# A change to a kernel

A Trainium2 kernel in Tile for eight cores. Each change is traced through the code before it is run; then its result is given, and at the end why.

## The reference

~~~python
import math
import jax, jax.numpy as jnp
from jax import lax
import numpy as np
D_MODEL = 1024
BATCH = 1
SEQ = 512
DEPTH = 1
ATTN_HEADS = 8
ATTN_HEAD_DIM = 64
ATTN_WIDTH = ATTN_HEADS * ATTN_HEAD_DIM
GMLP_GROUPS = 8
GMLP_GROUP_DIM = 64
GMLP_WIDTH = GMLP_GROUPS * GMLP_GROUP_DIM
MIX_WIDTH = ATTN_WIDTH + GMLP_WIDTH
IN_COLS = 3 * ATTN_WIDTH + 2 * GMLP_WIDTH
Q_BLOCK = 128
GMLP_CHUNK = 128
PEER_HEADS = 8
PEER_N_KEYS = 128
PEER_N_EXPERTS = PEER_N_KEYS * PEER_N_KEYS
PEER_QUERY_DIM = 256
PEER_HALF = PEER_QUERY_DIM // 2
PEER_TOPK = 16
PEER_TOKEN_BLOCK = 128
PLE_DIM = 256
LN_EPS = 1e-5
DEEPNORM_ALPHA = (2.0 * DEPTH) ** 0.25
DEEPNORM_BETA = (8.0 * DEPTH) ** -0.25
kernel_name = "hybrid_sb_attn_gmlp_peer_deepnorm"
def layer_norm(x, g, b):
    xf = x.astype(jnp.float32)
    mu = jnp.mean(xf, axis=-1, keepdims=True)
    var = jnp.mean(jnp.square(xf - mu), axis=-1, keepdims=True)
    y = (xf - mu) * lax.rsqrt(var + LN_EPS)
    return (y * g.astype(jnp.float32) + b.astype(jnp.float32)).astype(x.dtype)
def rms_norm(x, g):
    xf = x.astype(jnp.float32)
    y = xf * lax.rsqrt(jnp.mean(jnp.square(xf), axis=-1, keepdims=True) + LN_EPS)
    return (y * g.astype(jnp.float32)).astype(x.dtype)
def stick_breaking_attention(q, k, v):
    B, S, H, dh = q.shape
    nb = S // Q_BLOCK
    qh = q.transpose(0, 2, 1, 3)
    kh = k.transpose(0, 2, 1, 3)
    vh = v.transpose(0, 2, 1, 3)
    q_blocks = qh.reshape(B, H, nb, Q_BLOCK, dh).transpose(2, 0, 1, 3, 4)
    starts = jnp.arange(nb, dtype=jnp.int32) * Q_BLOCK
    scale = 1.0 / math.sqrt(dh)
    s_idx = jnp.arange(S, dtype=jnp.int32)
    def block(args):
        qb, start = args
        z = jnp.einsum('bhtd,bhsd->bhts', qb, kh).astype(jnp.float32) * scale
        t_idx = start + jnp.arange(Q_BLOCK, dtype=jnp.int32)
        mask = s_idx[None, :] < t_idx[:, None]
        log_beta = jax.nn.log_sigmoid(z)
        log_1m_beta = jnp.where(mask, jax.nn.log_sigmoid(-z), 0.0)
        suffix = lax.cumsum(log_1m_beta, axis=3, reverse=True) - log_1m_beta
        a = jnp.where(mask, jnp.exp(log_beta + suffix), 0.0)
        return jnp.einsum('bhts,bhsd->bhtd', a.astype(vh.dtype), vh)
    out = lax.map(block, (q_blocks, starts))
    return out.transpose(1, 0, 3, 2, 4).reshape(B, S, H * dh)
def gmlp_spatial_gating(u, v, vn_g, vn_b, w_s, b_s):
    B, S, _ = v.shape
    nc = S // GMLP_CHUNK
    v = layer_norm(v, vn_g, vn_b)
    vc = v.reshape(B, nc, GMLP_CHUNK, GMLP_GROUPS, GMLP_GROUP_DIM)
    causal = jnp.tril(jnp.ones((GMLP_CHUNK, GMLP_CHUNK), dtype=w_s.dtype))
    mixed = jnp.einsum('gts,bcsgd->bctgd', w_s * causal[None], vc)
    mixed = mixed + b_s.T[None, None, :, :, None]
    return u * mixed.reshape(B, S, GMLP_WIDTH)
def peer(x, w_q, sub_keys, u_tab, v_tab):
    B, S, D = x.shape
    q = (x @ w_q).reshape(B, S, PEER_HEADS, 2, PEER_HALF)
    scores = jnp.einsum('bshpk,hpnk->bshpn', q, sub_keys).astype(jnp.float32)
    s1, i1 = lax.top_k(scores[:, :, :, 0, :], PEER_TOPK)
    s2, i2 = lax.top_k(scores[:, :, :, 1, :], PEER_TOPK)
    cand = (s1[..., :, None] + s2[..., None, :]).reshape(B, S, PEER_HEADS, PEER_TOPK * PEER_TOPK)
    top_s, top_c = lax.top_k(cand, PEER_TOPK)
    ia = top_c // PEER_TOPK
    ib = top_c % PEER_TOPK
    ids = (jnp.take_along_axis(i1, ia, axis=-1) * PEER_N_KEYS
           + jnp.take_along_axis(i2, ib, axis=-1))
    gates = jax.nn.softmax(top_s, axis=-1).astype(x.dtype)
    T = B * S
    nblk = T // PEER_TOKEN_BLOCK
    xt = x.reshape(nblk, PEER_TOKEN_BLOCK, D)
    idt = ids.reshape(nblk, PEER_TOKEN_BLOCK, PEER_HEADS, PEER_TOPK)
    gt = gates.reshape(nblk, PEER_TOKEN_BLOCK, PEER_HEADS, PEER_TOPK)
    def block(args):
        xb, idb, gb = args
        ue = jnp.take(u_tab, idb, axis=0)
        h = jnp.einsum('thkd,td->thk', ue, xb)
        act = gb * jax.nn.gelu(h, approximate=False)
        ve = jnp.take(v_tab, idb, axis=0)
        return jnp.einsum('thk,thkd->td', act, ve)
    out = lax.map(block, (xt, idt, gt))
    return out.reshape(B, S, D)
def setup_float32(seed: int = 0) -> dict:
    key = jax.random.key(0)
    ks = jax.random.split(key, 24)
    f32 = jnp.float32
    n = lambda k, shape, s: jax.random.normal(k, shape, f32) * s
    L = DEPTH
    return {
        "x": n(ks[0], (BATCH, SEQ, D_MODEL), 1.0),
        "p": n(ks[1], (DEPTH, BATCH, SEQ, PLE_DIM), 1.0),
        "w_in": n(ks[2], (L, D_MODEL, IN_COLS), D_MODEL ** -0.5),
        "attn_out_g": 1.0 + n(ks[3], (L, ATTN_WIDTH), 0.05),
        "gmlp_vn_g": 1.0 + n(ks[4], (L, GMLP_WIDTH), 0.05),
        "gmlp_vn_b": n(ks[5], (L, GMLP_WIDTH), 0.02),
        "gmlp_ws": n(ks[6], (L, GMLP_GROUPS, GMLP_CHUNK, GMLP_CHUNK), GMLP_CHUNK ** -0.5),
        "gmlp_bs": 1.0 + n(ks[7], (L, GMLP_GROUPS, GMLP_CHUNK), 0.1),
        "gmlp_out_g": 1.0 + n(ks[8], (L, GMLP_WIDTH), 0.05),
        "w_out": n(ks[9], (L, MIX_WIDTH, D_MODEL), MIX_WIDTH ** -0.5 * DEEPNORM_BETA),
        "ln1_g": 1.0 + n(ks[10], (L, D_MODEL), 0.05),
        "ln1_b": n(ks[11], (L, D_MODEL), 0.02),
        "peer_wq": n(ks[12], (L, D_MODEL, PEER_HEADS * PEER_QUERY_DIM), D_MODEL ** -0.5),
        "peer_subkeys": n(ks[13], (L, PEER_HEADS, 2, PEER_N_KEYS, PEER_HALF), PEER_HALF ** -0.5),
        "peer_u": n(ks[14], (L, PEER_N_EXPERTS, D_MODEL), D_MODEL ** -0.5),
        "peer_v": n(ks[15], (L, PEER_N_EXPERTS, D_MODEL), DEEPNORM_BETA),
        "ln2_g": 1.0 + n(ks[16], (L, D_MODEL), 0.05),
        "ln2_b": n(ks[17], (L, D_MODEL), 0.02),
        "ple_wproj": n(ks[18], (L, PLE_DIM, D_MODEL), PLE_DIM ** -0.5 * DEEPNORM_BETA),
        "ple_wgate": n(ks[19], (L, D_MODEL, D_MODEL), D_MODEL ** -0.5),
        "ple_bgate": n(ks[20], (L, D_MODEL), 0.02),
        "ln3_g": 1.0 + n(ks[21], (L, D_MODEL), 0.05),
        "ln3_b": n(ks[22], (L, D_MODEL), 0.02),
    }
def reference_float32(x, p, w_in, attn_out_g, gmlp_vn_g, gmlp_vn_b, gmlp_ws, gmlp_bs, gmlp_out_g, w_out,
              ln1_g, ln1_b, peer_wq, peer_subkeys, peer_u, peer_v, ln2_g, ln2_b,
              ple_wproj, ple_wgate, ple_bgate, ln3_g, ln3_b):
    B, S, D = x.shape
    for i in range(DEPTH):
        h = x @ w_in[i]
        q, k, v, gu, gv = jnp.split(
            h, [ATTN_WIDTH, 2 * ATTN_WIDTH, 3 * ATTN_WIDTH, 3 * ATTN_WIDTH + GMLP_WIDTH], axis=-1)
        hs = (B, S, ATTN_HEADS, ATTN_HEAD_DIM)
        attn = stick_breaking_attention(q.reshape(hs), k.reshape(hs), v.reshape(hs))
        attn = rms_norm(attn, attn_out_g[i])
        gm = gmlp_spatial_gating(jax.nn.gelu(gu, approximate=False), jax.nn.gelu(gv, approximate=False),
                                 gmlp_vn_g[i], gmlp_vn_b[i], gmlp_ws[i], gmlp_bs[i])
        gm = rms_norm(gm, gmlp_out_g[i])
        mix = jnp.concatenate([attn, gm], axis=-1) @ w_out[i]
        x = layer_norm(DEEPNORM_ALPHA * x + mix, ln1_g[i], ln1_b[i])
        ffn = peer(x, peer_wq[i], peer_subkeys[i], peer_u[i], peer_v[i])
        x = layer_norm(DEEPNORM_ALPHA * x + ffn, ln2_g[i], ln2_b[i])
        gate = jax.nn.sigmoid(x @ ple_wgate[i] + ple_bgate[i])
        ple = gate * (p[i] @ ple_wproj[i])
        x = layer_norm(DEEPNORM_ALPHA * x + ple, ln3_g[i], ln3_b[i])
    return x
_drawn_inputs = setup_float32
def setup_float32(seed=0):
    import zlib
    import numpy as np
    out = dict(_drawn_inputs(seed))
    spreads = {}
    factors = {'gmlp_vn_b': 3.793, 'ln2_b': 2.969, 'ple_bgate': 29.207, 'ln3_b': 2.835}
    for name, (base, spread) in spreads.items():
        noise = np.random.default_rng([zlib.crc32(name.encode()), seed]).standard_normal(out[name].shape)
        drawn = base * np.exp(spread * noise) if base else spread * noise
        out[name] = __import__('jax').numpy.asarray(drawn.astype(out[name].dtype))
    for name, factor in factors.items():
        out[name] = (out[name] * factor).astype(out[name].dtype)
    return out
def setup_inputs():
    return {k: jnp.asarray(v).astype(jnp.bfloat16) for k, v in setup_float32(0).items()}
def reference(**inputs):
    out = reference_float32(**{k: v.astype(jnp.float32) for k, v in inputs.items()})
    return jax.tree.map(lambda v: v.astype(jnp.bfloat16), out)
~~~

## The kernel

This version passes the check below. Parts that the changes do not touch are left out, as marked.

~~~python
from concourse import mybir
import concourse.bass as bass
BF = mybir.dt.bfloat16
F32 = mybir.dt.float32
F16 = mybir.dt.float16
I32 = mybir.dt.int32
ALU = mybir.AluOpType
ACT = mybir.ActivationFunctionType
RG = [list(range(8))]
CORES = ("core_a", "core_b", "hbm")
ALPHA = 2.0 ** 0.25
EPS = 1e-5
# ... lines 13 to 31 left out
def _body(tc, nc, ins, out, pid, sb, ps):
    def T(shape, dt, name, **kw):
        return sb.tile(shape, dt, name=name, **kw)
    def P(shape, dt, name, tag, bufs):
        return ps.tile(shape, dt, name=name, tag=tag, bufs=bufs)
    def Z(shape, name, dt=F32):
        return P(shape, dt, name, "z", 4)
    def M(shape, name, dt=F32):
        return P(shape, dt, name, "m", 2)
    def TP(shape, name, dt=BF):
        return P(shape, dt, name, "tp", 2)
    dma = nc.sync.dma_start
    from concourse.masks import make_identity
    idb = T([128, 128], BF, "idb")
# ... lines 46 to 49 left out
    xf = T([128, 4, 1024], BF, "xf", tag="Fr")
    xs = ins["x"][0]
    win = T([128, 8, 8, 64], BF, "win", tag="or")
    w3 = ins["w_in"][0].rearrange("(k p) c -> p k c", p=128)
    def load_x(tt):
        dma(out=xf[:, tt, :], in_=xs[tt * 128:tt * 128 + 128, :])
    def load_win(slot, seg):
        dma(out=win[:, :, slot, :], in_=w3[:, :, bass.ds(pid * 64 + seg * 512, 64)])
# ... lines 58 to 66 left out
    wor = T([128, 8, 1024], BF, "wor", tag="wor")
# ... lines 68 to 76 left out
    vw = [T([128, 8, 1024], BF, f"vw{i}") for i in range(2)]
# ... lines 78 to 87 left out
    bsr = T([1, 128], BF, "bsr")
# ... lines 89 to 94 left out
        for dh in range(2):
            dma(out=x_nat[dh * 64:dh * 64 + 64, :], in_=xs[bass.ds(pid * 64, 64), dh * 512:dh * 512 + 512])
        dma(out=skn[:], in_=ins["peer_subkeys"][0, 0].rearrange("p n k -> n p k"))
# ... lines 98 to 102 left out
    rows = {}
    def load_rows(names):
        for nm, tag in names:
# ... lines 106 to 110 left out
        for nm, tag in names:
# ... lines 112 to 126 left out
    onesel = T([128, 1], BF, "onesel")
    nc.gpsimd.memset(onesel[:], 1.0 / 512)
    ones1 = T([1, 64], BF, "ones1")
    nc.gpsimd.memset(ones1[:], 1.0)
    epst = T([128, 1], F32, "epst")
# ... lines 132 to 140 left out
    iorep = T([128, 128, 16], F16, "iorep", tag="iorep")
    idh = T([128, 128], F16, "idh")
    nc.vector.tensor_copy(idh[:], idb[:])
    pairm = T([128, 128], F32, "pairm")
    for h in range(2):
        sl = slice(h * 64, h * 64 + 64)
        for c in range(2):
            nc.vector.tensor_scalar(out=pairm[sl, c * 64:c * 64 + 64], in0=idb[sl, sl], scalar1=1.0 / 1024, scalar2=None, op0=ALU.mult)
    pair4 = T([128, 128], F32, "pair4")
    for c in range(4):
        sl = slice(c * 32, c * 32 + 32)
# ... lines 152 to 157 stand in the diff
    mixa = T([128, 8, 64], F16, "mixa")
    x1A = [T([128, 8, 4, 64], F16, f"x1A{i}") for i in range(2)]
    keyr = T([64, 8, 48], F16, "keyr")
    with tc.collective(replica_groups=RG, shared_outs=[t[:] for t in [stall, mixg, mixa] + x1A + [keyr]], sems=6) as cc:
        sems = list(cc.sems)
        def send(dst, src, **kw):
            s = sems.pop(0)
            inc = cc.remote_dma_broadcast_einops(dst, src, remote_sem=s, **kw)
            return lambda: cc.wait_inc(s, inc, acquire=[dst])
        pw = M([128, 512], "pw")
# ... lines 168 to 182 stand in the diff
                nc.tensor.matmul(pd[:], warm[:, 0:128], warm[:], start=True, stop=True)
        psA = Z([128, 512], "psA")
        psB = Z([64, 512], "psB")
        for k in range(8):
            nc.tensor.matmul(psA[:], win[:, k, 0:2, :], xT[:, k, :], start=k == 0, stop=k == 7)
        for k in range(8):
            nc.tensor.matmul(psB[:], win[:, k, 2, :], xT[:, k, :], start=k == 0, stop=k == 7)
        gv = T([128, 4, 64], F16, "gv", tag="gv")
        nc.scalar.activation(gv[:], psV[:, :, 64:128], ACT.Gelu)
        vh = T([128, 4, 64], F16, "vh", tag="vh")
        nc.vector.tensor_copy(vh[:], psV[:, :, 0:64])
        gu = T([128, 512], F16, "gu", tag="fs2")
# ... lines 195 to 197 left out
        gsq = T([128, 4, 64], F32, "gsq", tag="e0")
        nc.vector.tensor_mul(gsq[:], gv[:], gv[:])
        nc.vector.tensor_reduce(out=gst[:, :, 0], in_=gv[:], axis=mybir.AxisListType.X, op=ALU.add)
        nc.vector.tensor_reduce(out=gst[:, :, 1], in_=gsq[:], axis=mybir.AxisListType.X, op=ALU.add)
        nc.vector.tensor_scalar(out=qT[0:64], in0=psA[0:64, :], scalar1=0.125, scalar2=None, op0=ALU.mult)
        nc.scalar.activation(gu[64:128, :], psA[64:128, :], ACT.Gelu)
        nc.scalar.preload_act_table(ACT.Softplus)
# ... lines 205 to 211 stand in the diff
        nc.tensor.transpose(pws[:], wsn[:], idb[:])
        pgo = TP([128, 8], "pgo")
        nc.tensor.transpose(pgo[:], gbo[:], idb[0:8, 0:8])
        for half in (1, 0):
            nc.vector.tensor_copy(kT[0:64, half * 256:half * 256 + 256], psB[:, half * 256:half * 256 + 256])
        zt = [None] * 4
        sp = T([128, 4, 512], F16, "sp", tag="gr2")
        for j in (3, 2, 1, 0):
            w = 512 - 128 * j
            z = Z([128, w], f"z{j}")
            nc.tensor.matmul(z[:], kT[0:64, j * 128:j * 128 + 128], qT[0:64, j * 128:], start=True, stop=False, skip_group_check=True)
            nc.tensor.matmul(z[:, 0:128], idb[:], zneg[:], start=False, stop=True, skip_group_check=True)
            zt[j] = z
            nc.scalar.activation(sp[:, j, 0:w], z[:], ACT.Softplus)
        nc.scalar.preload_act_table_set("natural_log_exp_and_others")
# ... lines 227 to 233 stand in the diff
        gmv = T([128, 4, 2], F32, "gmv")
        nc.vector.tensor_scalar(out=gmv[:], in0=gtot[:], scalar1=1.0 / 512, scalar2=None, op0=ALU.mult)
# ... lines 236 to 241 stand in the diff
        nc.vector.tensor_copy(goT[:], pgo[:])
        fold_wos(0, 8)
# ... lines 244 to 250 stand in the diff
        vlh = T([128, 4, 64], F16, "vlh", tag="vlh")
        nc.vector.tensor_add(vlh[:], vln[:], vnb[:].unsqueeze(1).to_broadcast([128, 4, 64]))
        aT = T([128, 4, 512], F16, "aT", tag="gr3")
        psO = M([64, 512], "psO")
        nc.tensor.matmul(psO[:], warm[:, 0:64], warm[:], start=True, stop=False, skip_group_check=True)
        for i in (3, 2, 1, 0):
            w = 512 - 128 * i
            for j in range(3, i - 1, -1):
                wj = 512 - 128 * j
                off = (j - i) * 128
                nc.tensor.matmul(zt[i][:, off:off + wj], (ntri if i == j else none_)[:], sp[:, j, 0:wj], start=False, stop=j == i, skip_group_check=True)
            nc.scalar.activation(aT[:, i, 0:w], zt[i][:], ACT.Exp)
        for i in (3, 2, 1, 0):
            c0 = i * 128
            nc.tensor.matmul(psO[:, c0:], vh[:, i, :], aT[:, i, 0:512 - c0], start=False, stop=i == 0, skip_group_check=True)
        mixO = T([64, 512], F16, "mixO", tag="mixO")
# ... lines 267 to 278 stand in the diff
        psk = TP([128, 2, 128], "psk")
        for pp in range(2):
            nc.tensor.transpose(psk[:, pp, :], skn[:, pp, :], idb[:])
        skT = T([128, 2, 128], BF, "skT", tag="skT")
        nc.vector.tensor_copy(skT[:], psk[:])
        pqs = []
        wqT = T([128, 2, 8, 128], BF, "wqT", tag="oa0")
        for pp in range(2):
            pq = TP([128, 8, 128], "pq")
            for k in range(8):
                nc.tensor.transpose(pq[:, k, :], wqn[:, k, pp * 128:pp * 128 + 128], idb[:])
            pqs.append(pq)
        nc.vector.tensor_copy(wqT[:, 0], pqs[0][:])
        nc.scalar.copy(wqT[:, 1], pqs[1][:])
        pgb = TP([128, 32], "pgb")
        nc.tensor.transpose(pgb[:], gb[:], idb[0:32, 0:32])
        gbT = T([128, 32], F32, "gbT")
# ... lines 296 to 301 stand in the diff
                nc.tensor.transpose(pu[:, k, :], un[a // 8][:, a % 8, k * 128:k * 128 + 128], idb[:])
            return pu
        def ft_ev(a, pu, eng):
            (nc.vector.tensor_copy if eng == 0 else nc.scalar.copy)(un[a // 8][:, a % 8, :], pu[:].rearrange("p k b -> p (k b)"))
# ... lines 306 to 373 stand in the diff
            for c in range(2):
                for dh in range(2):
                    k = dh * 4 + i * 2 + c
                    g, b = gbT[:, k:k + 1], gbT[:, 8 + k:9 + k]
                    if i == 0:
                        nc.vector.tensor_scalar(out=x1T[i][:, 2 * dh + c, :], in0=ptx[i][:, c, dh], scalar1=g, scalar2=b, op0=ALU.mult, op1=ALU.add)
                    else:
                        nc.scalar.activation(x1T[i][:, 2 * dh + c, :], ptx[i][:, c, dh], ACT.Identity, bias=b, scale=g)
            rx.append(send(x1A[i][:], x1T[i][:], repeat="R p c t -> S p R c t"))
# ... lines 383 to 399 stand in the diff
        x1n = T([128, 512], F32, "x1n", tag="yy2")
        nc.gpsimd.tensor_tensor(out=x1n[:], in0=z1[:], in1=rows["ln1_g"][:], op=ALU.mult)
        nc.gpsimd.tensor_tensor(out=x1n[:], in0=x1n[:], in1=rows["ln1_b"][:], op=ALU.add)
        for a in range(16):
            dma(out=vw[a // 8][:, a % 8, :], in_=v3[:, a, :])
        wgt = T([128, 8, 1024], BF, "wgt", tag="wor")
# ... lines 406 to 409 left out
        bgr = T([1, 1024], BF, "bgr", tag="tg")
        dma(out=bgr[:], in_=ins["ple_bgate"][:, :])
        pn = T([64, 256], BF, "pn")
        dma(out=pn[:], in_=ins["p"][0, 0])
        wpj = T([128, 2, 1024], BF, "wpj", tag="iorep")
        dma(out=wpj[:], in_=ins["ple_wproj"][0].rearrange("(k p) c -> p k c", p=128))
        gh = T([128, 16, 8, 64], F16, "gh", tag="gh")
        def hstep(a):
            ph = Z([128, 512], "ph")
            for k in KORD:
                xa, sl = xk(k)
# ... lines 421 to 423 left out
        for tt in range(4):
            for k in KORD:
                xa, sl = xk(k)
# ... lines 427 to 431 left out
        for tt in range(4):
# ... lines 433 to 457 left out
        for i0, ni, nj in groups:
            for dst, s1, s2, op in ((cand, v1[:], top[:, :, 1, :], ALU.add), (code, ia[:], ib[:], ALU.bitwise_or)):
                nc.vector.tensor_tensor(
                    out=dst[:, :, o:o + ni * nj].rearrange("p h (i j) -> p h i j", i=ni),
                    in0=s1[:, :, i0:i0 + ni].unsqueeze(3).to_broadcast([128, 4, ni, nj]),
                    in1=s2[:, :, 0:nj].unsqueeze(2).to_broadcast([128, 4, ni, nj]), op=op)
            o += ni * nj
        gexp = T([128, 4, NC_], F32, "gexp", tag="x_nat")
        nc.scalar.activation(gexp[:], cand[:], ACT.Exp)
# ... lines 467 to 473 stand in the diff
            for p0 in (0, 2):
                for tt in (p0, p0 + 1):
                    nc.vector.max(out=dst[:, tt, 0:8], in_=src[:, tt])
                for tt in (p0, p0 + 1):
                    nc.vector.match_replace(out=tmp[:, tt], in_to_replace=dst[:, tt, 0:8], in_values=src[:, tt], imm_value=imm)
                for tt in (p0, p0 + 1):
                    nc.vector.max(out=dst[:, tt, 8:16], in_=tmp[:, tt])
# ... lines 481 to 500 left out
        for u in range(2):
            sl = slice(u * 64, u * 64 + 64)
            nc.vector.tensor_copy(keys[:, :, u, 0:2, :], abi[sl])
            nc.vector.tensor_mul(keys[:, :, u, 2, :], graw[sl], gz[sl].unsqueeze(2).to_broadcast([64, 4, 16]))
        rkey = send(keyr[:], keys[:].rearrange("p u w v k -> p (u w) (v k)"), rearrange="R q S f -> S q R f")
        rkey()
    Gr01 = T([128, 2, 8, 16, 16], F16, "Gr01", tag="gr01")
# ... lines 508 to 516 stand in the diff
            nc.tensor.transpose(pkt[:, v, :], kv[:, v].rearrange("p r k -> p (r k)"), idh[0:64, 0:64])
        kT3 = T([128, 3, 64], F16, "kT3")
        nc.vector.tensor_copy(kT3[:], pkt[:])
        hstep(7)
        hstep(8)
        rG = []
        for tt in range(4):
            oa = T([128, 128, 16], F16, "oa", tag=f"oa{tt % 2}")
# ... lines 525 to 529 left out
            nc.vector.tensor_tensor(out=oa[:], in0=oa[:], in1=bc(2), op=ALU.mult)
            gs = T([128, 8, 16, 16], F16, "gs", tag="ga", bufs=2)
            for q in range(4):
                pg = (TP if q % 2 == 0 else M)([128, 4, 128], "pg", F32)
                for t in range(4):
                    nc.tensor.matmul(pg[:, t, :], ob[:, :, q * 4 + t], oa[:, :, q * 4 + t], start=True, stop=True)
                nc.scalar.copy(gs[:].rearrange("p s a t -> p (s a) t")[:, :, q * 4:q * 4 + 4], pg[:].rearrange("p t a -> p a t"))
# ... lines 537 to 542 stand in the diff
            rG[tt]()
            at = T([128, 16, 8, 16], F16, "at", tag="ga", bufs=2)
            grv = Gr[tt].rearrange("p r a t -> p a r t")
            for hf in range(2):
                sl = slice(hf * 8, hf * 8 + 8)
                nc.vector.tensor_tensor(out=at[:, sl], in0=gh[:, sl, :, tt * 16:tt * 16 + 16], in1=grv[:, sl], op=ALU.mult)
# ... lines 549 to 565 stand in the diff
                nc.tensor.transpose(ppT[:, k, :], pn[:, k * 128:k * 128 + 128], idb[0:64, 0:64])
            pT = T([128, 2, 64], BF, "pT")
            nc.vector.tensor_copy(pT[:], ppT[:])
            return pT
        def wproj2(pT):
            pps = M([128, 2, 256], "pps")
            for h in range(2):
                for k in range(2):
                    for c in range(4):
                        nc.tensor.matmul(pps[c * 32:c * 32 + 32, h, :], pT[:, k, h * 32:h * 32 + 32], wpj[:, k, c * 256:c * 256 + 256], start=k == 0, stop=k == 1, tile_position=(0, c * 32))
            pph = T([128, 2, 256], F16, "pph", tag="sq")
            nc.scalar.mul(pph[:], pps[:], 0.5)
# ... lines 578 to 651 stand in the diff
        nc.scalar.preload_act_table_set("natural_log_exp_and_others")
        for tt in range(4):
# ... lines 654 to 681 stand in the diff
    s = sems.pop(0)
    inc = cc.remote_dma_broadcast_einops(dst, src, remote_sem=s, **kw)
    return lambda: cc.wait_inc(s, inc, acquire=[dst])
~~~

## The check

Each version is built for the chip and then run in the instruction-level simulator with its race detector on. The run must end, and the outputs must be finite and agree with the reference within bounds. A version can fail by a data race, a semaphore race, a deadlock, NaN or inf, wrong values, a read of memory that it has not written, or a refusal by the build. The simulator fills memory that was never written with NaN and refuses most reads of bytes that still belong to an earlier tile. Tile gives a tile its slot at its first write; tiles of one tag take their slots in the order in which the code first writes them, while other ready work may be reordered; a deadlock over slots is found when the kernel is built. The race detector takes semaphore waits and drains, with what follows from them, as order. Queue order serves between TensorE's matmuls and transposes, except in the row-tile case below; on another engine it does not order a compute instruction's write after an earlier compute instruction's read, whatever the distance. It also counts as data races, when nothing orders them, two engines on one PSUM bank and 32-partition quadrant, reads included; two matmuls from different row tiles of one tiling mode into one bank and quadrant; and two Pool instructions in which different Q7 cores both read or both write the same 16 partitions, the cores being counted from each operand's start partition. A wait on an engine's compute instruction covers its earlier compute instructions. Most reads of SBUF or PSUM bytes last written under another tensor's name are refused, padding included.

## Change 1, to the kernel above

~~~diff
--- before.py
+++ after.py
@@ -152,6 +152,10 @@
         nc.vector.tensor_scalar(out=pair4[sl, :].rearrange("p (c t) -> p c t", c=4), in0=idb[sl, sl].unsqueeze(1).to_broadcast([32, 4, 32]), scalar1=1.0 / 1024, scalar2=None, op0=ALU.mult)
     perm = T([128, 128], F16, "perm")
     nc.vector.tensor_copy(perm[:].rearrange("p (c u q) -> p u c q", c=4, u=2), idb[:].rearrange("p (u c q) -> p u c q", u=2, c=4))
+    sel2 = T([128, 2, 2], BF, "sel2")
+    nc.vector.memset(sel2[:], 0.0)
+    for v in range(2):
+        nc.vector.memset(sel2[:, v, v:v + 1], 1.0)
     selm = T([128, 2, 2, 128], F16, "selm")
     stall = T([128, 8, 8], F32, "stall")
     mixg = T([128, 8, 64], F16, "mixg")
@@ -168,15 +172,16 @@
         for i in range(6):
             nc.tensor.matmul(pw[:], warm[:, 0:128], warm[:], start=True, stop=True)
         xT = T([128, 8, 512], BF, "xT", tag="gr01")
-        for tt in range(4):
-            px = Z([128, 8, 128], f"px{tt}", BF)
-            for k in range(8):
-                nc.tensor.transpose(px[:, k], xf[:, tt, k * 128:k * 128 + 128], idb[:])
-            (nc.scalar.copy if tt == 1 else nc.vector.tensor_copy)(xT[:, :, tt * 128:tt * 128 + 128], px[:])
         psV = M([128, 4, 128], "psV")
-        for tt in range(4):
-            for k in range(8):
-                nc.tensor.matmul(psV[:, tt, :], xT[:, k, tt * 128:tt * 128 + 128], win[:, k, 3:5, :], start=k == 0, stop=k == 7)
+        for t0 in (0, 2):
+            for tt in (t0, t0 + 1):
+                px = Z([128, 8, 128], f"px{tt}", BF)
+                for k in range(8):
+                    nc.tensor.transpose(px[:, k], xf[:, tt, k * 128:k * 128 + 128], idb[:])
+                (nc.scalar.copy if tt == 2 else nc.vector.tensor_copy)(xT[:, :, tt * 128:tt * 128 + 128], px[:])
+            for tt in (t0, t0 + 1):
+                for k in range(8):
+                    nc.tensor.matmul(psV[:, tt, :], xT[:, k, tt * 128:tt * 128 + 128], win[:, k, 3:5, :], start=k == 0, stop=k == 7)
         def dummy(n):
             pd = TP([128, 512], "pd", F32)
             for _ in range(n):
@@ -205,7 +210,6 @@
         rstall = send(stall[:], gst[:].rearrange("p a b -> p (a b)"), repeat="R p f -> S p R f")
         for i, nm in enumerate(("ln1_g", "ln1_b", "ln2_g", "ln2_b")):
             gdma(out=gb[i * 8:i * 8 + 8, :], in_=ins[nm][0].rearrange("(k p) -> k p", p=128))
-        nc.gpsimd.iota(iorep[:], [[1, 128], [0, 16]], base=0, channel_multiplier=0, allow_small_or_imprecise_dtypes=True)
         dma(out=junkf[:], in_=gst[0:8, 0:2, 0:2].rearrange("p a b -> p (a b)"))
         load_small()
         pws = TP([128, 128], "pws")
@@ -227,7 +231,7 @@
         wos = T([128, 8, 1024], F16, "wos", tag="gh")
         def fold_wos(lo, hi):
             for s in range(lo, hi):
-                nc.vector.tensor_scalar(out=wos[:, s, :], in0=wor[:, s, :], scalar1=goT[:, s:s + 1], scalar2=None, op0=ALU.mult)
+                (nc.gpsimd if s < 3 else nc.vector).tensor_scalar(out=wos[:, s, :], in0=wor[:, s, :], scalar1=goT[:, s:s + 1], scalar2=None, op0=ALU.mult)
         rstall()
         gtot = T([128, 4, 2], F32, "gtot")
         nc.vector.tensor_reduce(out=gtot[:].rearrange("p a b -> p (a b)"), in_=stall[:].rearrange("p r f -> p f r"), axis=mybir.AxisListType.X, op=ALU.add)
@@ -236,6 +240,9 @@
         gvar = T([128, 4], F32, "gvar")
         nc.vector.tensor_mul(gvar[:], gmv[:, :, 0], gmv[:, :, 0])
         nc.vector.tensor_sub(gvar[:], gmv[:, :, 1], gvar[:])
+        bsr2 = T([1, 2, 128], BF, "bsr2")
+        for i in range(2):
+            nc.vector.tensor_copy(bsr2[:, i, :], bsr[:])
         wT = T([128, 128], BF, "wT")
         nc.vector.tensor_mul(wT[:], pws[:], wmask[:])
         goT = T([128, 8], F32, "goT")
@@ -244,7 +251,7 @@
         grs = T([128, 4], F32, "grs")
         nc.scalar.activation(grs[:], gvar[:], ACT.Ln, bias=epst[:])
         nc.scalar.activation(grs[:], grs[:], ACT.Exp, scale=-0.5)
-        vln = T([128, 4, 64], F16, "vln", tag="e0v")
+        vln = T([128, 4, 64], F16, "vln", tag="e0")
         for c in range(4):
             nc.vector.tensor_scalar(out=vln[:, c, :], in0=gv[:, c, :], scalar1=gmv[:, c, 0:1], scalar2=grs[:, c:c + 1], op0=ALU.subtract, op1=ALU.mult)
         nc.vector.tensor_mul(vln[:], vln[:], vng[:].unsqueeze(1).to_broadcast([128, 4, 64]))
@@ -267,12 +274,14 @@
         nc.vector.tensor_copy(mixO[:, 0:256], psO[:, 0:256])
         nc.scalar.copy(mixO[:, 256:512], psO[:, 256:512])
         rma = send(mixa[0:64], mixO[:], rearrange="R p (S t) -> S p R t")
-        psG = Z([128, 512], "psG")
-        for c in range(4):
-            nc.tensor.matmul(psG[64:128, c * 128:c * 128 + 128], vlh[:, c, :], wT[:], start=True, stop=False, skip_group_check=True)
-            nc.tensor.matmul(psG[64:128, c * 128:c * 128 + 128], ones1[:], bsr[:], start=False, stop=True, skip_group_check=True)
         mixT = T([128, 512], F16, "mixT", tag="fs3")
-        nc.vector.tensor_mul(mixT[64:128, :], gu[64:128, :], psG[64:128, :])
+        psG = [Z([128, 256], f"psG{i}") for i in range(2)]
+        for i in range(2):
+            nc.tensor.matmul(psG[i][64:128, :], ones1[:], bsr2[:].rearrange("p a b -> p (a b)"), start=True, stop=False, skip_group_check=True)
+            for c in (2 * i, 2 * i + 1):
+                nc.tensor.matmul(psG[i][64:128, (c % 2) * 128:(c % 2) * 128 + 128], vlh[:, c, :], wT[:], start=False, stop=c % 2 == 1, skip_group_check=True)
+        for i in range(2):
+            nc.vector.tensor_mul(mixT[64:128, i * 256:i * 256 + 256], gu[64:128, i * 256:i * 256 + 256], psG[i][64:128, :])
         rmg = send(mixg[64:128], mixT[64:128, :], rearrange="R p (S t) -> S p R t")
         dma(out=junk[:], in_=mixT[64:72, 0:8])
         load_u(4, 12)
@@ -296,6 +305,30 @@
         nc.vector.tensor_copy(gbT[:], pgb[:])
         ax = T([128, 512], F32, "ax", tag="tg")
         nc.vector.tensor_scalar(out=ax[:], in0=x_nat[:], scalar1=ALPHA, scalar2=None, op0=ALU.mult)
+        rma()
+        rmg()
+        mix = (mixa, mixg)
+        msq = T([128, 8, 64], BF, "msq", tag="e1")
+        psP = [M([128, 512], f"psP{g}") for g in range(2)]
+        for g in range(2):
+            sl = slice(g * 64, g * 64 + 64)
+            nc.vector.tensor_mul(msq[sl], mix[g][sl], mix[g][sl])
+        rms = T([128, 2], F32, "rms")
+        for g in range(2):
+            sl = slice(g * 64, g * 64 + 64)
+            for s in range(8):
+                for dh in range(2):
+                    nc.tensor.matmul(psP[g][dh * 64:dh * 64 + 64, :], mix[g][sl, s, :], wos[sl, s, dh * 512:dh * 512 + 512], start=s == 0, stop=s == 7)
+            psS = TP([128, 1], f"psS{g}", F32)
+            for s in range(8):
+                for dh in range(2):
+                    nc.tensor.matmul(psS[dh * 64:dh * 64 + 64, :], msq[sl, s, :], onesel[sl], start=s == 0, stop=s == 7)
+            nc.scalar.activation(rms[:, g:g + 1], psS[:], ACT.Ln, bias=epst[:])
+            nc.scalar.activation(rms[:, g:g + 1], rms[:, g:g + 1], ACT.Exp, scale=-0.5)
+        y1 = T([128, 512], F32, "y1", tag="yy")
+        st1 = T([128, 2], F32, "st1")
+        nc.vector.scalar_tensor_tensor(out=ax[:], in0=psP[0][:], scalar=rms[:, 0:1], in1=ax[:], op0=ALU.mult, op1=ALU.add)
+        nc.vector.scalar_tensor_tensor(out=y1[:], in0=psP[1][:], scalar=rms[:, 1:2], in1=ax[:], op0=ALU.mult, op1=ALU.add, accum_out=st1[:, 0:1])
         def ft_mm(a):
             pu = Z([128, 8, 128], f"pu{a}", BF)
             for k in range(8):
@@ -306,68 +339,37 @@
         def ft(a, eng):
             ft_ev(a, ft_mm(a), eng)
         wp = T([128, 8, 256], F16, "wp", tag="ga", bufs=2)
+        pwps = []
         for k2 in range(4):
-            pwp = M([128, 2, 256], "pwp")
+            pwp = Z([128, 2, 256], "pwp")
             for kk in range(2):
                 for pp in range(2):
                     nc.tensor.matmul(pwp[:, kk, pp * 128:pp * 128 + 128], wqT[:, pp, k2 * 2 + kk, :], skT[:, pp, :], start=True, stop=True)
-            (nc.vector.tensor_copy if k2 % 2 == 0 else nc.scalar.copy)(wp[:, k2 * 2:k2 * 2 + 2, :], pwp[:])
-        ft(0, 0)
-        ft(1, 1)
-        ft(2, 0)
-        ft(3, 1)
-        rma()
-        rmg()
-        mix = (mixa, mixg)
-        msq = T([128, 8, 64], BF, "msq", tag="e1")
-        psP = [M([128, 512], f"psP{g}") for g in range(2)]
-        for g in range(2):
-            sl = slice(g * 64, g * 64 + 64)
-            nc.vector.tensor_mul(msq[sl], mix[g][sl], mix[g][sl])
-        for s in range(8):
-            for dh in range(2):
-                for g in range(2):
-                    sl = slice(g * 64, g * 64 + 64)
-                    nc.tensor.matmul(psP[g][dh * 64:dh * 64 + 64, :], mix[g][sl, s, :], wos[sl, s, dh * 512:dh * 512 + 512], start=s == 0, stop=s == 7)
-            if s == 2:
-                psS = [TP([128, 1], f"psS{g}", F32) for g in range(2)]
-                for s2 in range(8):
-                    for dh in range(2):
-                        for g in range(2):
-                            sl = slice(g * 64, g * 64 + 64)
-                            nc.tensor.matmul(psS[g][dh * 64:dh * 64 + 64, :], msq[sl, s2, :], onesel[sl], start=s2 == 0, stop=s2 == 7)
-        rms = T([128, 2], F32, "rms")
-        for g in range(2):
-            nc.scalar.activation(rms[:, g:g + 1], psS[g][:], ACT.Ln, bias=epst[:])
-        nc.scalar.activation(rms[:], rms[:], ACT.Exp, scale=-0.5)
-        y1 = T([128, 512], F32, "y1", tag="yy")
-        st1 = T([128, 2], F32, "st1")
-        nc.vector.scalar_tensor_tensor(out=ax[:], in0=psP[0][:], scalar=rms[:, 0:1], in1=ax[:], op0=ALU.mult, op1=ALU.add)
-        nc.vector.scalar_tensor_tensor(out=y1[:], in0=psP[1][:], scalar=rms[:, 1:2], in1=ax[:], op0=ALU.mult, op1=ALU.add, accum_out=st1[:, 0:1])
-        def layer_norm_stats(y, st, nm):
-            sq = T([128, 512], BF, "sq", tag="sq")
-            nc.scalar.activation(sq[:], y[:], ACT.Square, accum_out=st[:, 1:2])
-            if nm == "1":
-                pus.append(ft_mm(4))
-                pus.append(ft_mm(5))
-            pst = TP([128, 2], "pst" + nm, F32)
-            nc.tensor.matmul(pst[:], pairm[:], st[:], start=True, stop=True)
-            mv = T([128, 2], F32, "mv" + nm)
-            nc.vector.tensor_copy(mv[:], pst[:])
-            nvar = T([128, 1], F32, "nvar" + nm)
-            nc.vector.scalar_tensor_tensor(out=nvar[:], in0=mv[:, 0:1], scalar=mv[:, 0:1], in1=mv[:, 1:2], op0=ALU.mult, op1=ALU.subtract)
-            rs = T([128, 1], F32, "rs" + nm)
-            nc.scalar.activation(rs[:], nvar[:], ACT.Ln, bias=epst[:], scale=-1.0)
-            nc.scalar.activation(rs[:], rs[:], ACT.Exp, scale=-0.5)
-            return mv, rs
-        pus = []
-        mv1, rs1 = layer_norm_stats(y1, st1, "1")
+            pwps.append(pwp)
+        def wp_ev(k2, eng):
+            (nc.vector.tensor_copy if eng == 0 else nc.scalar.copy)(wp[:, k2 * 2:k2 * 2 + 2, :], pwps[k2][:])
+        sq = T([128, 512], BF, "sq", tag="sq")
+        nc.scalar.activation(sq[:], y1[:], ACT.Square, accum_out=st1[:, 1:2])
+        wp_ev(0, 0)
+        wp_ev(1, 1)
+        pst = TP([128, 2], "pst1", F32)
+        nc.tensor.matmul(pst[:], pairm[:], st1[:], start=True, stop=True)
+        mv1 = T([128, 2], F32, "mv1")
+        nvar1 = T([128, 1], F32, "nvar1")
+        nc.vector.tensor_copy(mv1[:], pst[:])
+        nc.vector.scalar_tensor_tensor(out=nvar1[:], in0=mv1[:, 0:1], scalar=mv1[:, 0:1], in1=mv1[:, 1:2], op0=ALU.mult, op1=ALU.subtract)
+        rs1 = T([128, 1], F32, "rs1")
+        nc.scalar.activation(rs1[:], nvar1[:], ACT.Ln, bias=epst[:], scale=-1.0)
+        nc.scalar.activation(rs1[:], rs1[:], ACT.Exp, scale=-0.5)
+        wp_ev(2, 0)
+        pus = [ft_mm(0)]
         z1 = T([128, 512], F16, "z1", tag="zz")
         nc.vector.tensor_scalar(out=z1[:], in0=y1[:], scalar1=mv1[:, 0:1], scalar2=rs1[:], op0=ALU.subtract, op1=ALU.mult)
         ptx = [TP([128, 2, 2, 64], f"ptx{i}", F16) for i in range(2)]
         for c in range(4):
             nc.tensor.transpose(ptx[c // 2][:, c % 2], z1[:, c * 128:c * 128 + 128], idh[:])
-        pus.append(ft_mm(6))
+        pus.append(ft_mm(1))
+        pus.append(ft_mm(2))
         x1T = [T([128, 4, 64], F16, f"x1T{i}", tag=f"xxT{i}") for i in range(2)]
         rx = []
         for i in range(2):
@@ -383,17 +385,15 @@
         def xk(k):
             return x1A[(k // 2) % 2], 2 * (k // 4) + k % 2
         KORD = (0, 1, 4, 5, 2, 3, 6, 7)
-        nc.gpsimd.memset(selm[:], 0.0)
-        for h in range(2):
-            for c2 in range(2):
-                nc.vector.tensor_copy(selm[:, h, c2, :].rearrange("p (d c t) -> p d c t", d=2, c=2)[:, :, c2, :], idb[:].rearrange("p (d h t) -> p d h t", d=2, h=2)[:, :, h, :])
-        for a in range(4, 7):
-            ft_ev(a, pus[a - 4], a % 2)
-        for a in range(7, 12):
+        wp_ev(3, 1)
+        for a in range(0, 3):
+            ft_ev(a, pus[a], a % 2)
+        for a in range(3, 9):
             ft(a, a % 2)
         nc.scalar.preload_act_table(ACT.Gelu)
         rx[0]()
         rx[1]()
+        nc.gpsimd.iota(iorep[:], [[1, 128], [0, 16]], base=0, channel_multiplier=0, allow_small_or_imprecise_dtypes=True)
         dma(out=junk[0:1], in_=x1A[1][0:1, 0, 0, 0:8])
         load_u(12, 16)
         load_rows((("ln1_g", "rg"), ("ln1_b", "rb")))
@@ -467,7 +467,9 @@
         nc.scalar.preload_act_table(ACT.Gelu)
         for a in range(3, 7):
             hstep(a)
-            ft(9 + a, 1)
+            ft(3 + 2 * a, 1)
+            if a < 6:
+                ft(4 + 2 * a, 1)
         th = T([128, 4, 16], F32, "th")
         def top16(dst, src, imm):
             tmp = T([128, 4, NC_], F32, "c2", tag="fs2")
@@ -508,9 +510,9 @@
     Gr = [Gr01[:, 0], Gr01[:, 1]] + [T([128, 8, 16, 16], F16, f"Gr{i}", tag=f"gr{i}")[:] for i in (2, 3)]
     Frt = T([128, 2, 8, 256], F16, "Frt", tag="Fr")
     Ort = T([128, 2, 8, 256], BF, "Ort", tag="or")
-    with tc.collective(replica_groups=RG, shared_outs=[Gr01[:], Gr[2], Gr[3], Frt[:], Ort[:]], sems=10) as cc:
+    with tc.collective(replica_groups=RG, shared_outs=[Gr01[:], Gr[2], Gr[3], Frt[:], Ort[:]], sems=13) as cc:
         sems = list(cc.sems)
-        kv = T([64, 3, 8, 16], F16, "kv")
+        kv = T([64, 3, 8, 16], F16, "kv", tag="kv")
         nc.vector.tensor_copy(kv[:], keyr[:].rearrange("p r (v k) -> p v r k", v=3))
         pkt = TP([128, 3, 64], "pkt", F16)
         for v in range(3):
@@ -537,6 +539,10 @@
             rG.append(send2(cc, sems, Gr[tt], gs[:], rearrange="R p S a t -> S p R a t"))
             for a in ((9, 10), (11, 12), (13, 14), (15,))[tt]:
                 hstep(a)
+        nc.gpsimd.memset(selm[:], 0.0)
+        for h in range(2):
+            for c2 in range(2):
+                nc.vector.tensor_copy(selm[:, h, c2, :].rearrange("p (d c t) -> p d c t", d=2, c=2)[:, :, c2, :], idb[:].rearrange("p (d h t) -> p d h t", d=2, h=2)[:, :, h, :])
         x1h = T([128, 512], F16, "x1h", tag="zz")
         nc.scalar.mul(x1h[:], x1n[:], ALPHA)
         def make_at(tt):
@@ -549,17 +555,45 @@
             return at
         rF = []
         def v_step(tt, at, hooks):
-            pf = [Z([128, 512], f"pf{dh}") for dh in range(2)]
-            for a in range(16):
-                for dh in range(2):
-                    nc.tensor.matmul(pf[dh][:], at[:, a].rearrange("p r t -> p (r t)"), vw[a // 8][:, a % 8, dh * 512:dh * 512 + 512], start=a == 0, stop=a == 15)
-                if a in hooks:
-                    hooks[a]()
+            last = tt == 3
+            pf0 = Z([128, 512], "pf0")
+            if last:
+                pf1 = [Z([128, 256], f"pf1{i}") for i in range(2)]
+            else:
+                pf1 = [Z([128, 512], "pf1")]
+            n1 = len(pf1)
+            w1 = 512 // n1
             fs = T([128, 2, 512], F16, "fs", tag=f"fs{tt % 2}")
-            for dh in range(2):
-                (nc.vector.tensor_copy if dh == 0 else nc.scalar.copy)(fs[:, dh], pf[dh][:])
+            def mm0(a):
+                nc.tensor.matmul(pf0[:], at[:, a].rearrange("p r t -> p (r t)"), vw[a // 8][:, a % 8, 0:512], start=a == 0, stop=a == 15)
+            def mm1(a):
+                for i in range(n1):
+                    nc.tensor.matmul(pf1[i][:], at[:, a].rearrange("p r t -> p (r t)"), vw[a // 8][:, a % 8, 512 + i * w1:512 + i * w1 + w1], start=a == 0, stop=a == 15)
             u = tt % 2
-            rF.append(send2(cc, sems, Frt[u * 64:u * 64 + 64, tt // 2], fs[:].rearrange("p d f -> p (d f)"), rearrange="R (S q) (c f) -> S (c q) R f", sizes={"c": 4}))
+            dst = Frt[u * 64:u * 64 + 64, tt // 2]
+            if last:
+                for a in range(16):
+                    mm0(a)
+                    if a % 2 == 0 and a // 2 in hooks:
+                        hooks[a // 2]()
+                nc.scalar.copy(fs[:, 0], pf0[:])
+                rF.append(send2(cc, sems, dst[0:32], fs[:, 0], rearrange="R (S q) (c f) -> S (c q) R f", sizes={"c": 2}))
+                for a in range(16):
+                    mm1(a)
+                    if a % 2 == 0 and 8 + a // 2 in hooks:
+                        hooks[8 + a // 2]()
+                nc.vector.tensor_copy(fs[:, 1, 0:256], pf1[0][:])
+                nc.scalar.copy(fs[:, 1, 256:512], pf1[1][:])
+                rF.append(send2(cc, sems, dst[32:64], fs[:, 1], rearrange="R (S q) (c f) -> S (c q) R f", sizes={"c": 2}))
+            else:
+                for a in range(16):
+                    mm0(a)
+                    mm1(a)
+                    if a in hooks:
+                        hooks[a]()
+                nc.vector.tensor_copy(fs[:, 0], pf0[:])
+                nc.scalar.copy(fs[:, 1], pf1[0][:])
+                rF.append(send2(cc, sems, dst, fs[:].rearrange("p d f -> p (d f)"), rearrange="R (S q) (c f) -> S (c q) R f", sizes={"c": 4}))
         def wproj1():
             ppT = TP([128, 2, 64], "ppT")
             for k in range(2):
@@ -578,74 +612,111 @@
             return pph
         class Tail:
             pass
-        def t_stats(o, y, nm):
+        def t_stats(o, y, nm, on_act):
             sq = T([128, 256], BF, "sqt", tag="skn")
-            nc.scalar.activation(sq[:], y, ACT.Square, accum_out=o.st[:, 1:2])
-            def fin():
+            if on_act:
+                nc.scalar.activation(sq[:], y, ACT.Square, accum_out=o.st[:, 1:2])
+            else:
+                nc.vector.scalar_tensor_tensor(out=sq[:], in0=y, scalar=1.0, in1=y, op0=ALU.mult, op1=ALU.mult, accum_out=o.st[:, 1:2])
+            def fin(want_std):
                 o.pst = TP([128, 2], "pstt", F32)
                 nc.tensor.matmul(o.pst[:], pair4[:], o.st[:], start=True, stop=True)
                 o.mv = T([128, 2], F32, f"mvt{nm}")
                 nc.vector.tensor_copy(o.mv[:], o.pst[:])
                 nv = T([128, 1], F32, f"nvt{nm}")
                 nc.vector.scalar_tensor_tensor(out=nv[:], in0=o.mv[:, 0:1], scalar=o.mv[:, 0:1], in1=o.mv[:, 1:2], op0=ALU.mult, op1=ALU.subtract)
-                o.rs = T([128, 1], F32, f"rst{nm}")
-                nc.scalar.activation(o.rs[:], nv[:], ACT.Ln, bias=epst[:], scale=-1.0)
-                nc.scalar.activation(o.rs[:], o.rs[:], ACT.Exp, scale=-0.5)
+                o.rs = T([128, 2], F32, f"rst{nm}")
+                nc.scalar.activation(nv[:], nv[:], ACT.Ln, bias=epst[:], scale=-1.0)
+                if want_std:
+                    o.ms = T([128, 2], F16, f"mst{nm}")
+                    nc.vector.tensor_scalar(out=o.ms[:, 0:1], in0=o.mv[:, 0:1], scalar1=-1.0, scalar2=None, op0=ALU.mult)
+                    nc.scalar.activation(o.ms[:, 1:2], nv[:], ACT.Exp, scale=0.5)
+                nc.scalar.activation(o.rs[:, 0:1], nv[:], ACT.Exp, scale=-0.5)
             return fin
         def t1(h):
             o = Tail()
             rF[2 * h]()
             rF[2 * h + 1]()
+            if h == 1:
+                rF[4]()
             pr = M([128, 256], "pr")
             for c2 in range(2):
                 nc.tensor.matmul(pr[:], selm[:, h, c2, :], x1h[:, c2 * 256:c2 * 256 + 256], start=c2 == 0, stop=False)
             for r in range(8):
                 nc.tensor.matmul(pr[:], perm[:], Frt[:, h, r, :], start=False, stop=r == 7)
             o.st = T([128, 2], F32, f"stt{h}")
-            o.y = T([128, 256], F32, f"y2{h}", tag=("fs2", "fs3")[h])
+            o.y = T([128, 256], F16, f"y2{h}", tag=("mixO", "kv")[h])
             nc.vector.tensor_scalar(out=o.y[:], in0=pr[:], scalar1=1.0, scalar2=0.0, op0=ALU.mult, op1=ALU.add, accum_out=o.st[:, 0:1])
-            o.fin = t_stats(o, o.y[:], f"{h}a")
+            o.fin = t_stats(o, o.y[:], f"{h}a", True)
             return o
-        def t1b(h, o):
-            o.fin()
-            nc.scalar.preload_act_table(ACT.Tanh)
-            o.z = T([128, 256], F16, f"z2{h}", tag=("gv", "vh")[h])
-            nc.vector.tensor_scalar(out=o.z[:], in0=o.y[:], scalar1=o.mv[:, 0:1], scalar2=o.rs[:], op0=ALU.subtract, op1=ALU.mult)
         def t2(h, o):
             pt = TP([128, 2, 4, 32], "ptt", F16)
             for cc_ in range(2):
-                nc.tensor.transpose(pt[:, cc_].rearrange("p c t -> p (c t)"), o.z[:, cc_ * 128:cc_ * 128 + 128], idh[:])
-            tmp = T([128, 2, 4, 32], F32, f"tmpt{h}", tag="mixO")
-            g4 = gbT[:, 16:24].rearrange("p (d c) -> p c d", c=2).unsqueeze(3).to_broadcast([128, 2, 4, 32])
-            b4 = gbT[:, 24:32].rearrange("p (d c) -> p c d", c=2).unsqueeze(3).to_broadcast([128, 2, 4, 32])
-            nc.vector.tensor_tensor(out=tmp[:], in0=pt[:], in1=g4, op=ALU.mult)
-            o.xT = T([128, 8, 32], F16, f"x2T{h}", tag=f"xxT{h}")
-            nc.vector.tensor_tensor(out=o.xT[:].rearrange("p (d c) t -> p c d t", c=2), in0=tmp[:], in1=b4, op=ALU.add)
+                nc.tensor.transpose(pt[:, cc_].rearrange("p c t -> p (c t)"), o.y[:, cc_ * 128:cc_ * 128 + 128], idh[:])
+            o.xT = T([128, 2, 4, 32], F16, f"x2T{h}", tag=f"xxT{h}")
+            nc.vector.tensor_copy(o.xT[:], pt[:])
+        def t2b(h, o):
+            o.pgt = M([128, 256], "pgt")
+            for k in range(8):
+                for c in range(4):
+                    nc.tensor.matmul(o.pgt[c * 32:c * 32 + 32, :], o.xT[:, k % 2, k // 2, :], wgf[:, k, c * 256:c * 256 + 256], start=k == 0, stop=False, tile_position=(0, c * 32), skip_group_check=True)
+        def t1b(h, o):
+            o.fin(True)
+            nc.scalar.mul(o.rs[:, 1:2], o.rs[:, 0:1], 0.5)
+            nc.scalar.preload_act_table(ACT.Tanh)
+        def t3(h, o, pph):
+            pm = TP([2, 128], "pm", F16)
+            nc.tensor.transpose(pm[:], o.ms[:], idh[:])
+            mr = T([2, 128], F16, f"mr{h}")
+            nc.vector.tensor_copy(mr[:], pm[:])
+            for c in range(4):
+                nc.tensor.matmul(o.pgt[c * 32:c * 32 + 32, :], mr[:, c * 32:c * 32 + 32], csb[:, c * 256:c * 256 + 256], start=False, stop=True, tile_position=(0, c * 32), skip_group_check=True)
+            o.z = T([128, 256], F16, f"z2{h}", tag=("gv", "vh")[h])
+            nc.vector.tensor_scalar(out=o.z[:], in0=o.y[:], scalar1=o.mv[:, 0:1], scalar2=o.rs[:, 0:1], op0=ALU.subtract, op1=ALU.mult)
             o.xn = T([128, 256], F32, f"x2n{h}", tag=("e0", "e1")[h])
             nc.vector.tensor_mul(o.xn[:], o.z[:], rows["ln2_g"][:])
             nc.vector.tensor_add(o.xn[:], o.xn[:], rows["ln2_b"][:])
-        def t3(h, o, pph):
-            pgt = M([128, 256], "pgt")
-            for c in range(4):
-                nc.tensor.matmul(pgt[c * 32:c * 32 + 32, :], ones1[:, 0:32], bgr[:, c * 256:c * 256 + 256], start=True, stop=False, tile_position=(0, c * 32), skip_group_check=True)
-            for k in range(8):
-                for c in range(4):
-                    nc.tensor.matmul(pgt[c * 32:c * 32 + 32, :], o.xT[:, k, :], wgt[:, k, c * 256:c * 256 + 256], start=False, stop=k == 7, tile_position=(0, c * 32), skip_group_check=True)
             tg = T([128, 256], F32, f"tgt{h}", tag="x_nat")
-            nc.scalar.activation(tg[:], pgt[:], ACT.Tanh, scale=0.5)
+            nc.scalar.activation(tg[:], o.pgt[:], ACT.Tanh, scale=o.rs[:, 1:2])
             nc.scalar.preload_act_table_set("natural_log_exp_and_others")
             nc.vector.scalar_tensor_tensor(out=tg[:], in0=tg[:], scalar=1.0, in1=pph[:, h, :], op0=ALU.add, op1=ALU.mult)
-            nc.vector.scalar_tensor_tensor(out=o.y[:], in0=o.xn[:], scalar=ALPHA, in1=tg[:], op0=ALU.mult, op1=ALU.add, accum_out=o.st[:, 0:1])
-            o.fin = t_stats(o, o.y[:], f"{h}b")
+            o.y3 = T([128, 256], F32, f"y3{h}", tag=("fs2", "fs3")[h])
+            nc.vector.scalar_tensor_tensor(out=o.y3[:], in0=o.xn[:], scalar=ALPHA, in1=tg[:], op0=ALU.mult, op1=ALU.add, accum_out=o.st[:, 0:1])
+            o.fin = t_stats(o, o.y3[:], f"{h}b", False)
         def t4(h, o):
-            o.fin()
-            nc.vector.scalar_tensor_tensor(out=o.y[:], in0=o.y[:], scalar=o.mv[:, 0:1], in1=rows["ln3_g"][:], op0=ALU.subtract, op1=ALU.mult)
+            o.fin(False)
+            nc.vector.scalar_tensor_tensor(out=o.y3[:], in0=o.y3[:], scalar=o.mv[:, 0:1], in1=rows["ln3_g"][:], op0=ALU.subtract, op1=ALU.mult)
             ob_ = T([128, 256], BF, f"obt{h}", tag=("vlh", "skT")[h])
-            nc.vector.scalar_tensor_tensor(out=ob_[:], in0=o.y[:], scalar=o.rs[:], in1=rows["ln3_b"][:], op0=ALU.mult, op1=ALU.add)
-            send2(cc, sems, Ort[:, h], ob_[:], repeat="R p f -> S p R f")()
+            nc.vector.scalar_tensor_tensor(out=ob_[:], in0=o.y3[:], scalar=o.rs[:, 0:1], in1=rows["ln3_b"][:], op0=ALU.mult, op1=ALU.add)
             ov = out[0].rearrange("(r h t) (c f) -> h c t r f", r=8, h=2, c=4)
-            for c in range(4):
-                dma(out=ov[h, c], in_=Ort[c * 32:c * 32 + 32, h])
+            n = 2
+            rO = [send2(cc, sems, Ort[i * 64:i * 64 + 64, h], ob_[i * 64:i * 64 + 64], repeat="R p f -> S p R f") for i in range(n)]
+            for i in range(n):
+                rO[i]()
+                for c in (2 * i, 2 * i + 1):
+                    dma(out=ov[h, c], in_=Ort[c * 32:c * 32 + 32, h])
+        wgf = wgt[:].rearrange("p k c -> p (k c)").bitcast(F16).rearrange("p (k c) -> p k c", k=8)
+        accs = {}
+        def gate_acc(k):
+            for v, off in ((0, 16), (1, 24)):
+                if k == 0:
+                    accs[v] = T([128, 1024], F32, f"acc{v}", tag=f"oa{v}")
+                    nc.vector.tensor_scalar(out=accs[v][:], in0=wgt[:, 0, :], scalar1=gbT[:, off:off + 1], scalar2=None, op0=ALU.mult)
+                else:
+                    nc.vector.scalar_tensor_tensor(out=accs[v][:], in0=wgt[:, k, :], scalar=gbT[:, off + k:off + k + 1], in1=accs[v][:], op0=ALU.mult, op1=ALU.add)
+            nc.vector.tensor_scalar(out=wgf[:, k, :], in0=wgt[:, k, :], scalar1=gbT[:, 16 + k:17 + k], scalar2=None, op0=ALU.mult)
+        csb = T([2, 1024], F16, "csb", tag="ob0c")
+        acch = T([128, 2, 1024], F16, "acch", tag="ob0")
+        def gate_rows():
+            for v in range(2):
+                nc.vector.tensor_copy(acch[:, v, :], accs[v][:])
+        def gate_rows2():
+            for dh in range(2):
+                pc = TP([2, 512], "pc", F32)
+                for v in range(2):
+                    nc.tensor.matmul(pc[:], sel2[:, v, :], acch[:, v, dh * 512:dh * 512 + 512], start=v == 0, stop=False)
+                nc.tensor.matmul(pc[:], sel2[0:1, 1, :], bgr[:, dh * 512:dh * 512 + 512], start=False, stop=True)
+                nc.scalar.copy(csb[:, dh * 512:dh * 512 + 512], pc[:])
         at = make_at(0)
         nxt = {}
         box = {}
@@ -654,28 +725,36 @@
             if tt < 3:
                 nxt[tt + 1] = make_at(tt + 1)
             hooks = {}
+            if tt == 0:
+                for k in range(5):
+                    gate_acc(k)
             if tt == 1:
+                for k in range(5, 8):
+                    gate_acc(k)
+                gate_rows()
                 hooks[2] = lambda: box.__setitem__("p", wproj1())
                 hooks[8] = lambda: box.__setitem__("p", wproj2(box["p"]))
+                hooks[14] = gate_rows2
             if tt == 2:
                 hooks[4] = lambda: box.__setitem__("t", t1(0))
-                hooks[9] = lambda: t1b(0, box["t"])
-                hooks[14] = lambda: t2(0, box["t"])
+                hooks[7] = lambda: t2(0, box["t"])
+                hooks[8] = lambda: t1b(0, box["t"])
+                hooks[10] = lambda: t2b(0, box["t"])
+                hooks[13] = lambda: t3(0, box["t"], box["p"])
             if tt == 3:
-                hooks[2] = lambda: t3(0, box["t"], box["p"])
-                hooks[8] = lambda: t4(0, box["t"])
+                hooks[2] = lambda: t4(0, box["t"])
             v_step(tt, at if tt == 0 else nxt[tt], hooks)
         def keep_warm(n):
             pd = Z([128, 512], "pd2")
             for _ in range(n):
                 nc.tensor.matmul(pd[:], idb[:], vw[0][:, 0, 0:512], start=True, stop=True)
-        keep_warm(7)
+        keep_warm(6)
         o = t1(1)
-        keep_warm(5)
+        keep_warm(1)
+        t2(1, o)
+        keep_warm(2)
         t1b(1, o)
-        keep_warm(6)
-        t2(1, o)
-        keep_warm(4)
+        t2b(1, o)
         t3(1, o, box["p"])
         t4(1, o)
 def send2(cc, sems, dst, src, **kw):
~~~

### Trace

1. Hunks in order.
- `sel2` [128,2,2] BF is added, by memsets.
- The `xT` transposes run in pairs with `psV` (M) between them; one copy changes engine.
- The `iorep` iota moves after `rx[1]()`.
- `fold_wos` slots 0 to 2 go to Pool.
- `bsr2` [1,2,128] is added.
- `vln` goes from tag `e0v` to `e0`.
- `psG` becomes two Z tiles of 256 columns.
- The `rma`/`rmg` waits and `psP`, `psS`, `rms`, `y1` move up. `pwp` goes from M to Z. `layer_norm_stats` is inlined, and the `ft` order changes.
- `selm` is filled in the second collective.
- The `ft` calls for 9 to 15 move beside `hstep`.
- The second collective has `sems=13`; `kv` gets a tag.
- `v_step` splits the last trip. The tail uses raw `y` with folded gate weights, `csb`, `acch`, `wgf`. Output is sent in halves.

2. `psV` is one bank: 4×128 fp32. Each `tt` group runs k=0..7 with `start=k == 0` and finishes before the next. A later start clears bits only, not the finished sums. Trip t0=0 reads `xT` columns 0..255, both copied in the preceding loop; t0=2 reads 256..511. Four `px` tiles fit the four Z slots. This closes at `for tt in (t0, t0 + 1)`.

3. Is `iorep` written before its readers and before `wpj`, which shares the tag? The iota precedes `dma(out=wpj[:]...)` in code, as it did before, so first writes keep the order iorep, wpj. The readers lie in omitted lines; no printed line between the old and new places reads it.

4. Pool `tensor_scalar` has SBUF operands `wor`, `goT`, `wos`, all starting at partition 0. Each core serves its own 16 partitions in every operand, so no two cores meet. `goT` is copied just before, on DVE, and Tile adds the semaphore. `wgt` in tag `wor` comes after the folds. PSUM is not touched.

5. `vln` in `e0`: `gsq` is 4·64·4 = 1024 bytes and is last read by the reduce into `gst`; `vln` is 512 bytes, first written later. `x2n0` comes after `vlh` has read `vln`. No cycle of slots.

6. `psG[i]`: the bias matmul writes 256 columns of partitions 64..127 with start. Then c=0 writes columns 0..127 and c=1 columns 128..255 without start, so both add. For i=1, c=2,3 use (c%2)*128 = 0,128. The two copies in `bsr2` give the bias row per chunk. The Trainium skill's PSUM page says a start clears the whole bank in the written quadrants; here only the first matmul of each bank has it. DVE reads `psG[0]` in another bank than `psG[1]`.

7. Middle block slots. M order is pw, psV, psO, psP0, psP1: `psP0` follows `psV` (read by `gv`, `vh`), `psP1` follows `psO` (read by `mixO`). TP: pgb, psS0, psS1, pst1, ptx0, ptx1, each predecessor read first. In `psS`, dh=0 and dh=1 are different quadrants, so interleaved starts do not clear each other. g=0 and g=1 are different row tiles; their outputs go to `psP[0]`/`psS0` and `psP[1]`/`psS1`, never one bank.

8. Does holding four `pwp` in Z deadlock? They fill all four slots. `wp_ev(0,0)`, `wp_ev(1,1)`, `wp_ev(2,0)` release three; `ft_mm(0)`, `ft_mm(1)`, `ft_mm(2)` need three. `wp_ev(3,1)` and `ft_ev(0..2)` come before `ft(3)`. Closed. The `mv1`, `nvar1`, `rs1` formulas equal the removed function.

9. Coverage of `ft`: 0..2, then 3..8. With a=3: 9, 10; a=4: 11, 12; a=5: 13, 14; a=6: 15. Every index occurs once. `load_u(12, 16)` precedes 12, and `hstep(7)` onward come later still.

10. Semaphores: `rG` takes 4, `rF` 1+1+1+2 = 5, `rO` 2×2 = 4, which makes 13. The first collective takes stall, rma, rmg, rx twice, rkey: 6. Waits: `t1(0)` takes rF[0], rF[1]; `t1(1)` takes rF[2], rF[3], rF[4]. `rO` is popped and waited singly. Within one collective no semaphore serves two sends.

11. Last-trip shapes: `fs[:, 0]` is [128,512]; S=8, q=16, c=2, f=256, so (c q)=32 matches `dst[0:32]`, that is `Frt[64:96, 1]`. The second send fills `Frt[96:128, 1]`. The former c=4 mapping put c=2,3 at offsets 32..63, which agrees. The copy to `fs[:, 1]` does not touch bytes being sent from `fs[:, 0]`. Banks: `pf0`, `pf1` pair, three Z slots, each its own bank; `keep_warm` takes later slots. The only hook, 2, fires at a=4.

12. Gate algebra: x2 = (y−μ)·r·g + b. The argument is 0.5·r·[y(gW) − μ·colsum(gW) + σ(bW + bg)]. `ms` = (−μ, σ), with σ = exp(0.5·ln) from the in-place Ln in `nv`; `csb` row 0 is Σ`acc0`, row 1 Σ`acc1` plus `bgr`; scale `rs[:, 1:2]` is 0.5·r. `sel2[:, v, :]` has its one in column v, so v=0 feeds row 0 only; `sel2[0:1, 1, :]` adds `bgr` to row 1. Signs agree.

13. In-place `wgf`: for each k both accumulators read `wgt[:, k, :]` before the fp16 product overwrites the same bytes, element on element. k=0..4 at tt=0, 5..7 at tt=1, and the first reader is `t2b` at tt=2, hook 10. Would the view escape tracking or carry another name? It is a bitcast of the same tile `wgt`, with equal element size, so it stays the same tensor.

14. Transposed index: `pt[:, cc_, c, t]` holds feature (2c+cc_)·128+p; `o.xT[:, k % 2, k // 2, :]` picks it for k. `gbT[:, 16+k]`, `24+k` hold `ln2_g`, `ln2_b` of k. Correct.

15. Groups in `pgt`: start at k=0 per c, each c its own quadrant; the K=2 `mr` matmul ends it at row position 0, so no second row tile. `pm` is fp16 out for fp16 in. `gate_rows2` (tt=1, hook 14) fills `csb` before `t3` at hook 13 of tt=2. Mixed BF/F16 operands such as `sel2` with `acch` occur already as `vlh` with `wT`.

16. Reused tags: acc 4096 bytes equals `oa`'s 128·16·2; `y21` in `kv` is 512 against 768, after `pkt` read `kv`; `y20` in `mixO` 512 against 1024. `csb` adds 2048 bytes; `acch` needs 4096 under `ob0`, whose other users are in omitted lines, so no total can be formed.

17. DVE Square: `scalar_tensor_tensor(... op0=mult, op1=mult, accum_out=...)`. Is the accumulation a sum when op1 is mult? Printed uses have op1 add only, and the Trainium skill does not say. The accumulator is F32, so it is not low precision. The point stays open. fp16 `y` and `acch` errors near 2^-11 are below bf16 output rounding.

18. `selm` is now written after the `rG` loop and before `t1(0)` reads it. `rO[i]` sends 64 partitions and the DMAs for c=2i, 2i+1 read exactly those after the wait.

19. Weighing: no ordering, slot or count fault was found. The riskiest new access is the in-place `wgf` write, closed by both accumulator reads standing before it in `gate_acc`. What remains open is the accumulate meaning in step 17 and space. The forecast is a pass.

Verdict before the run: it passes the check (chance of passing: 80 in 100).

### Result

The version passed the check.

## Why change 1 passed

A near version gave wrong values:

~~~text
AssertionError: relative error 1.772695e-01 > 2e-2
assert 0.1772695081413555 < 0.02
~~~

From that version to this one:

~~~diff
--- before.py
+++ after.py
@@ -468,7 +468,7 @@
         for a in range(3, 7):
             hstep(a)
-            ft(9 + a, 1)
+            ft(3 + 2 * a, 1)
             if a < 6:
-                ft(13 + a - 3, 1)
+                ft(4 + 2 * a, 1)
         th = T([128, 4, 16], F32, "th")
         def top16(dst, src, imm):
~~~

The easiest place to break was the schedule of `ft`. Each `ft(a, eng)` transposes the eight 128×128 blocks of `un[a // 8][:, a % 8]` on TensorE and copies them back over the same bytes. The rule comes from the code: every index 0 to 15 must be passed exactly once, because an index left out stays untransposed and an index passed twice is turned back.

`pus` covers 0 to 2 and `ft(a, a % 2)` covers 3 to 8. In the second loop, `ft(3 + 2 * a, 1)` for a=3..6 gives 9, 11, 13, 15. `ft(4 + 2 * a, 1)` for a=3..5 gives 10, 12, 14. Together that is sixteen indices, each once.

The near version called `ft(9 + a, 1)` and, under `if a < 6`, `ft(13 + a - 3, 1)`, which gives 12, 13, 14, 15 and 13, 14, 15. Indices 9, 10 and 11 were never transposed, and 13, 14 and 15 were transposed twice. The blocks of six of the sixteen indices therefore ended in their loaded orientation. Shapes, slots and semaphores were unaffected and every byte was written, so the run ended finite with `relative error 1.772695e-01 > 2e-2`. The message names no tensor. These calls are the only difference, so they are the cause; that the error enters through `hstep` is likely, since its matmul lines are left out.

On a chip. No chip run of this version is shown, and a pass in the simulator leaves that open.

The trace in hindsight. Step 9 decided it: it listed 9 to 15 from the two expressions and found that "Every index occurs once", which is the count the near version breaks. Step 1 has two slips, neither of which bears on the result. It says that one `xT` copy changes engine, but two do: tt=1 goes from ScalarE to VectorE, and tt=2 goes from VectorE to ScalarE. It also says that the `ft` calls for 9 to 15 move beside `hstep`, but 12 to 15 already stood there as `ft(9 + a, 1)`, so only 9 to 11 move. Recounted: the semaphores are 4+5+4 = 13, and `acch` is 2·1024·2 = 4096 bytes. The pass settles two doubts: step 17 for the simulator, where `accum_out` with `op1=ALU.mult` gave a usable sum, and step 16, where space sufficed. Step 3 (the readers of `iorep`) and step 16 (the other users of `ob0`) rested on left-out lines. Step 17 was left open as a guess.

To carry over. When in-place transposes are redistributed over several loops, list every index each loop passes and check that the union covers the range exactly once, since a second in-place transpose silently undoes the first.
